# A change to a kernel

A Trainium2 kernel in raw Bass. Each change is traced through the code before it is run; then its result is given, and at the end why.

## The inputs

From the reference program:

~~~python
D_MODEL = 1024
BATCH = 1
SEQ = 128
DEPTH = 2
DEC_BATCH = 1
DEC_SEQ = 512
PAST_LEN = 128
GRID_W = 64
HEAD_DIM = 64
DIFF_HEADS = 4
DIFF_V_DIM = 2 * HEAD_DIM
MLA_HEADS = 8
MLA_Q_RANK = 256
MLA_KV_RANK = 128
MLA_NOPE_DIM = 64
MLA_ROPE_DIM = 32
MLA_QK_DIM = MLA_NOPE_DIM + MLA_ROPE_DIM
MLA_V_DIM = 64
GQA_HEADS = 8
GQA_KV_HEADS = 2
GQA_REP = GQA_HEADS // GQA_KV_HEADS
D_FF = 2816
CONV_WIDTH = 3
ROPE_BASE = 10000.0
NORM_EPS = 1e-6
Q_BLOCK = 128
N_BRANCH = 3
A_WIDTH = DIFF_HEADS * DIFF_V_DIM
B_WIDTH = MLA_HEADS * MLA_V_DIM
C_WIDTH = GQA_HEADS * HEAD_DIM
IN_SIZES = (2 * DIFF_HEADS * HEAD_DIM,
            2 * DIFF_HEADS * HEAD_DIM,
            DIFF_HEADS * DIFF_V_DIM,
            MLA_Q_RANK,
            MLA_KV_RANK + MLA_ROPE_DIM,
            GQA_HEADS * HEAD_DIM,
            GQA_KV_HEADS * HEAD_DIM,
            GQA_KV_HEADS * HEAD_DIM,
            N_BRANCH * D_MODEL)
IN_COLS = sum(IN_SIZES)
~~~

The reference program's inputs, by name, type and shape:

~~~text
x_prompt: float32 [1, 128, 1024]
x_sample: float32 [1, 512, 1024]
c: float32 [1, 1024]
cache_diff_k: float32 [1, 2, 128, 2, 4, 64]
cache_diff_v: float32 [1, 2, 128, 4, 128]
cache_mla_ckv: float32 [1, 2, 128, 128]
cache_mla_kpe: float32 [1, 2, 128, 32]
cache_gqa_k: float32 [1, 2, 128, 2, 64]
cache_gqa_v: float32 [1, 2, 128, 2, 64]
c_ctx: float32 [1024]
w_ada: float32 [2, 1024, 6144]
b_ada: float32 [2, 6144]
norm_mix: float32 [2, 1024]
w_in: float32 [2, 1024, 5792]
diff_qk_norm: float32 [2, 2, 64]
diff_lambda: float32 [2, 4, 64]
diff_out_norm: float32 [2, 128]
mla_q_norm: float32 [2, 256]
w_mla_q_up: float32 [2, 256, 768]
mla_kv_norm: float32 [2, 128]
w_mla_kv_up: float32 [2, 128, 1024]
mla_qk_norm: float32 [2, 2, 96]
gqa_qk_norm: float32 [2, 2, 64]
w_branch_a: float32 [2, 512, 1024]
w_branch_b: float32 [2, 512, 1024]
w_branch_c: float32 [2, 512, 1024]
w_o: float32 [2, 1024, 1024]
norm_ffn: float32 [2, 1024]
w_up: float32 [2, 1024, 5632]
conv_w: float32 [2, 3, 5632]
conv_b: float32 [2, 5632]
w_down: float32 [2, 2816, 1024]
~~~

## The kernel

This version passes the check below. Parts that the changes do not touch are left out, as marked.

~~~python
import functools
import math
from contextlib import ExitStack
import numpy as np
import concourse.bass as bass
from concourse import mybir
F32 = mybir.dt.float32
F32R = mybir.dt.float32r
ALU = mybir.AluOpType
ACT = mybir.ActivationFunctionType
AX = mybir.AxisListType
ds = bass.ds
P = 128
D, DEPTH, SEQ, DEC, PAST = 1024, 2, 128, 512, 128
# ... lines 15 to 25 left out
KD = D // P
# ... lines 27 to 30 left out
SUB = 1024
# ... lines 32 to 36 left out
NGAIN = 834
# ... lines 38 to 53 left out
def build_plan():
    plan = []
# ... lines 56 to 61 left out
        plan.append(dict(step=kind, l=at["l"], **k))
# ... lines 63 to 109 left out
        add(kind, sub=count["gemm"] % 2, **k)
# ... lines 111 to 221 left out
    def item(kind, width, groups, gains, rope, tile, **k):
        it = dict(kind=kind, width=width, groups=groups, gains=gains, rope=rope, tile=tile, bank=tile, **k)
# ... lines 224 to 227 left out
    def turn(it, other):
        at["turned"] = bank = other if at["turned"] == 5 else 5
        add("turn", it=it, bank=bank)
# ... lines 231 to 233 left out
    def accs(its, late, of=(3, 4)):
        for i, it in enumerate(its):
            for x, at_i in zip(late, of):
                if i == at_i:
                    turn(x, 7)
            add("acc", it=it)
    def chunk(w, first, prev, late=(), cache=None):
        accs(prev, late)
        for s in range(4):
            gemm("tm", w=w, s=s, first=first, after_norm=first and w == 512)
            for it in prev[2 * s:2 * s + 2]:
                add("tick", it=it)
            if s == 2 and prev:
                add("flush")
            if s == 1 and cache is not None:
                turn_cache(cache)
            for it in prev[max(0, 2 * s - 3):2 * s - 1] if s in (1, 2) else ():
                turn(it, 7)
        return prev[3:]
    def finish(its, gates, late=()):
        early = 3 if late else 5
        accs(its[0:early], ())
        for i, it in enumerate(its[0:3 if late else 4]):
            if i == 2 and not late:
                prefetch(2)
            add("tick", it=it)
        gate()
        for it in late:
            turn(it, 7)
        if late:
            accs(its[3:], ())
            add("tick", it=its[3])
        turn(its[0], 4)
        quarters = [part for _ in range(gates - 1) for _, part in quarter_gates()]
        for i, it in enumerate(its[1:]):
            if i == 1:
                add("tick", it=its[4])
                add("flush")
            for part in quarters[i * (gates - 1):(i + 1) * (gates - 1)]:
                part()
            turn(it, 4)
    def attention(br, pairs, fill, hooks={}, left=(), spread=2, ends=()):
        seq = []
        for i, p in enumerate(pairs):
# ... lines 278 to 280 left out
        for i, c in enumerate(seq):
# ... lines 282 to 289 left out
        for i in range(cycles):
            for step in hooks.get(i - len(seq), ()):
# ... lines 292 to 295 left out
            if i < len(seq):
                add("score", turned=bool(left) and i in (1, 2), **seq[i])
# ... lines 298 to 312 left out
            for _, part in ends[{0: slice(0, 2), 1: slice(2, 3)}.get(i - len(seq) + 1, slice(0))]:
# ... lines 314 to 348 left out
    def head(l, left):
# ... lines 350 to 357 left out
        if l:
            prefetch(1)
            plan.extend(left[:1])
# ... lines 361 to 363 left out
            add("norm", which=0, bank=6, of=2)
# ... lines 365 to 369 left out
            add("apply", which=0, ks=range(2), kept=False)
            prefetch(2)
            add("next_mod")
            add("apply", which=0, ks=range(2, 6), kept=False)
    def mixers(more):
        aq = [item("aq", 512, [(0, 8, HD)], [G_DQ], "h" if t else None, t) for t in range(NT)]
        ak = [item("ak", 512, [(0, 8, HD)], [G_DK], "h" if t else None, t) for t in range(NT)]
        if at["l"]:
            add("cache", b=0)
            for s in range(4):
                if s == 2:
                    add("apply", which=0, ks=range(6, KD), kept=False)
# ... lines 382 to 408 left out
        add("tick", it=cached)
        add("flush")
        for s in range(4):
            gemm("tm", w=BW, s=s, first=True, after_norm=False)
            if s == 0:
                at["turned"] = 4
                turn(cached, 4)
        finish(bq, 2)
        for half in range(2):
# ... lines 418 to 427 left out
            for i, it in enumerate(its):
# ... lines 429 to 434 left out
                add("tick", it=it)
# ... lines 436 to 439 left out
                if i >= 3:
                    turn(its[i - 3], 4)
                if i == 8:
                    prefetch(2)
            add("flush")
# ... lines 445 to 453 left out
            attention("B", range(2 * half, 2 * half + 2), [ada_steps] * (4 + (3 - half) * more) + [split_steps] * half,
                      spread=-half, ends=ends if half else (),
                      left=[lambda it=it: turn(it, 4) for it in its[-3:]])
# ... lines 457 to 467 left out
        attention("C", range(NH), [quarter_gates] * 4,
                  {-14: [dict(kind="load_gains", of=at["l"] + 1)], -5: [dict(kind="gains", of=at["l"] + 1)]} if more else {})
        ada_turn()
        assert count["ada"] == (len(ADA_ORDER) if not more else ADA_TAIL[0] - len(ADA_NEXT))
        add("mod", part=1, of=at["l"])
        if more:
            add("mod", part=0, of=at["l"] + 1)
        branch(2)
    def fm_steps(kind, width, k):
        def unit(s, a, **first):
            out = [dict(step="unit", src=kind, slot=s, a=a, of=k["l"], **k)]
            for j in range(2):
                out.append(dict(step="split", l=k["l"], slot=s, sub=j, off=j * width, width=width, last=j == 1,
# ... lines 481 to 491 left out
    def first_up(before, **k):
        assert not pending and count["gemm"] == count["split"]
# ... lines 494 to 497 left out
        plan.append(u[0])
        for i in (1, 3):
            plan.append(dict(u[i], sub=u[i]["sub"] + 2))
        u = over(1, 1, 0)
        plan.append(u[0])
        plan.extend(before)
        add("up_both", nf=n)
        plan.extend(u[2:] + over(0, 2, 1))
        add("loop", n=n // 2 - 2, body=over(1, 3, 2) + over(0, 4, 3))
        plan.extend(over(1, n - 1, n - 2))
        count["unit"] += n
        return fm_left("up", n, k)
    def fm_units(kind, n, width, before, between=(), lag=0, early=(), **k):
        assert not pending and count["gemm"] == count["split"]
# ... lines 512 to 518 stand in the diff
        return fm_left(kind, n, k)
    def ffn(l):
        last = [dict(step="merge", l=l, b=2, k=KD // 2 - 1)]
        last += [dict(step="msplit", l=l, ks=(i, i + 1), later=KD - 2 - i) for i in (KD - 4, KD - 2)]
        left = fm_units("wo", KD // 2, SUB, [], lag=2, early=last, between=[dict(step="zero", l=l, what="wo"), dict(step="load_tail", l=l)], l=l)
        def step(kind, **k):
            return dict(step=kind, l=l, **k)
        def tails(kind, js):
            return [step(kind, i=i) for i in js]
        def stats(js):
            return [step("stat", i=i, src=(None, 0, 1)[i], bank=6, last=i == 2) for i in js]
        own, next_split = left[:1], [dict(step="split", l=l, slot=1, sub=0, off=0, width=SUB, last=False, cols=None, early=True)]
        norm2 = stats([0]) + tails("tail", [0]) + stats([1, 2]) + [step("norm", which=1, bank=6, of=3)]
        norm2 += next_split + tails("tail", [1, 2]) + [step("spread", which=1, unread=0)] + tails("tail", [3]) + tails("tail_turn", range(4))
        norm2 += [step("apply", which=1, ks=range(KD), kept=False), step("tail_mod")]
        for f0, nf in FPARTS:
            if f0:
                left = fm_units("up", nf, SUB, left, lag=1, l=l, f0=f0, nf=nf)
                add("zero", what="down")
            else:
                left = first_up(own + norm2, l=l, f0=f0, nf=nf)
            left = fm_units("down", KD, nf // 2 * P, left, lag=2, l=l, f0=f0, nf=nf, squares=f0 > 0 and l + 1 < DEPTH)
# ... lines 541 to 549 left out
    plan.extend(left)
    assert count["gate"] == 3 * KD * DEPTH and count["ada"] == len(ADA_ORDER)
    look_back(plan)
    return plan
def look_back(plan):
# ... lines 555 to 558 left out
    for s in plan:
# ... lines 560 to 563 left out
        elif k == "unit":
            s["lo_back"] = splits - used[s["slot"]]
            s["after"] = reader.get(s["slot"])
            reader[s["slot"]] = s["src"]
        elif k == "split":
            s["ahead"] = 0 if s.get("early") else splits - gemms
            splits += 1
            used[s["slot"]] = splits
        elif k == "norm":
            normed = applied
        elif k == "apply":
            applied += len(s["ks"])
        if k in ("tm", "gate", "branch", "wo", "up", "down"):
# ... lines 577 to 591 left out
        elif k == "tick":
# ... lines 593 to 596 left out
        elif k == "turn":
            s["item_back"] = len(ticks) - 1 - ticks.index(id(s["it"]))
def signals(s):
    k = s["step"]
    it = s.get("it")
    if k == "load_params":
        return dict(rows_loaded=16 * 7)
    if k == "load_gains":
        return dict(gains_loaded=16 * 7)
    if k == "params":
        return dict(rows_turned=1, par_ready=1)
    if k == "gains":
        return dict(gain_ready=3, lam_step=5, lam_exp=1)
# ... lines 610 to 614 left out
        return dict(ropes_loaded=32)
    if k == "keep":
        return dict(nrs_kept=1)
    if k == "mod_pair":
        return dict(mod_ready=3)
    if k == "ada_row":
        return dict(pair3_read=1)
    if k == "ada_turn":
        return dict(ada_done=1)
    if k == "load_next":
        return dict(tail_full=16 * len(ADA_NEXT))
    if k == "next_mod":
        return dict(mod_ready=2)
    if k == "load_tail":
        return dict(tail_full=16 * len(ADA_TAIL))
    if k == "tail":
        return dict(tail_summed=1, tail_read=1)
    if k == "tail_turn":
        return dict(ada_done=1)
    if k == "tail_mod":
        return dict(mod_ready=1)
    if k == "mod":
        return dict(mod_ready=2)
    if k == "norm":
        return dict(sums_read=1, nrs_ready=1, diag_ready=NT)
    if k == "stat":
        return dict(stat_done=int(s["last"]))
    if k == "up_both":
        return dict(sub_done=2)
    if k == "spread":
        return dict(bc_done=1)
    if k == "apply":
        return dict.fromkeys(("hf_ready", "hhi_ready", "hlo_ready", *(() if s["kept"] else ("xn_done",))), len(s["ks"]))
    if k == "xn":
        return dict(xn_done=len(s["ks"]))
    if k == "split":
        return dict(hi_ready=1, lo_ready=1)
    if k == "tm":
        return dict(sub_done=1, acc_done=NT - 1 if s["s"] == 3 else 0)
    if k == "ada":
        return dict(ada_summed=1)
    if k in ("gate", "branch", "wo", "up", "down"):
        return dict(sub_done=1, **(dict(pair3_read=1) if k == "gate" else {}))
    if k == "cache":
        return dict(cache_loaded=48 if s["b"] == 0 else 32)
    if k == "turnc":
        return dict(t_done=1, t_copied=1)
# ... lines 662 to 664 left out
        return dict(sub_done=1, pair3_read=1) if s["whole"] else dict(half_done=1, pair3_read=1)
    if k == "acc":
        out = dict(acc_copied=1)
        if it["tile"] == 0:
            out["ctx_out"] = {"av": 16, "ck": 16, "bq": 32}.get(it["kind"], 0)
        return out
    if k == "tick":
# ... lines 672 to 674 left out
        return dict(out, item_ready=1)
    if k == "turn":
        out = dict(t_done=1, t_copied=1)
        if it["tile"] == 0:
            out["ctx_out"] = {"ak": 32, "ck": 16}.get(it["kind"], 0)
        return out
    if k == "upmm":
        return dict(up_done=1)
    if k == "score":
        if s["q"] == 0:
            return dict(cscore_done=1, cmax_ready=1, csub_ready=1)
        return dict(score0_done=1, score1_done=1, max_ready=2)
    if k == "expo":
        return dict(cexp_done=1) if s["q"] == 0 else dict(exp_done=2)
# ... lines 689 to 691 left out
        return dict(rden_done=2, p_ready=1) if s["br"] == "A" else dict(rden_done=2, p_ready=2)
    if k == "turnp":
        return dict(pt_done=1, **({"ptd_copied": 1} if s["j"] == 1 else {"pta_copied": 1}))
    if k == "values":
        return dict(av_done=1, av_read=1 if s["last"] else 0)
    if k == "osq":
        return dict(osq_ready=2)
    if k == "ostat":
        return dict(osum_ready=2, oeps_ready=1, omean_ready=1, ors_ready=1, o_scaled=2)
    if k == "oturn":
        return dict(oturn_done=2, o_normed=2)
    if k == "osplit":
        return dict(ohi_ready=4, olo_ready=4)
    if k == "merge":
        return dict(fm_read=2, mg_ready=2 if s["b"] else 0)
    if k == "msplit":
        return dict(mhi_ready=len(s["ks"]), mlo_ready=len(s["ks"]))
    if k == "zero":
        return dict(zeroed=1)
    if k == "wo_out":
        return dict(fm_read=2, sq_ready=2)
    if k == "down_out":
        return dict(fm_read=1, sq_ready=int(s["squares"]))
    if k == "wo_out2":
        return dict(sq_added=2)
    if k == "down_out2":
        return dict(sq_added=int(s["squares"]))
    if k == "up_out":
        return dict(v_ready=2, tap_done=2, fm_read=2)
    if k == "up_out2":
        return dict(silu_done=1, prod_ready=1, ahi_ready=1, alo_ready=1)
    return {}
def total(plan):
    out = {}
    for s in plan:
        for name, n in (total(s["body"]) if s["step"] == "loop" else signals(s)).items():
            out[name] = out.get(name, 0) + n * (s["n"] if s["step"] == "loop" else 1)
# ... lines 729 to 732 left out
class Count:
    def __init__(self):
        self.n, self.turn, self.per_turn = {}, 0, {}
    def __call__(self, name, more=0):
        v = self.n.get(name, 0) + more + (0 if name in DMA_SEMS else CREDIT)
        if self.per_turn.get(name, 0):
            v = v + self.turn * self.per_turn[name]
        return v
    def past(self, s, times=1):
        for name, n in (total(s["body"]) if s["step"] == "loop" else signals(s)).items():
            self.n[name] = self.n.get(name, 0) + n * times
DMA_SEMS = {"tail_full", "ropes_loaded", "rows_loaded", "gains_loaded", "raw_full0", "raw_full1", "cache_loaded", "ctx_out",
            *(f"ada_full{u}" for u in range(ADA_FIRST // 2))}
def walk(eng, plan, wanted, emit, count):
    for s in plan:
        if s["step"] == "loop":
            if any(x["step"] in wanted for x in s["body"]):
                with eng.Fori(0, s["n"]) as turn:
                    count.turn, count.per_turn = turn, total(s["body"])
                    before = dict(count.n)
# ... lines 753 to 756 left out
                    count.n, count.turn, count.per_turn = before, 0, {}
# ... lines 758 to 774 left out
def program(nc, x_ctx, x_lat, c_lat, cache_dk, cache_dv, cache_ckv, cache_kpe, cache_gk, cache_gv, c_ctx,
# ... lines 776 to 780 left out
    with ctx:
# ... lines 782 to 801 left out
        gains = sb("gains", [P, NGAIN])
        lam2, lame, neglam, dgain = sb("lam2", [P, 2]), sb("lame", [P, 2]), sb("neglam", [P, 1]), sb("dgain", [P, 1])
        mod = sb("mod", [P, DEPTH, 6 * KD, 2])
# ... lines 805 to 839 left out
        (ahi, alo, va, vg, adaw, room, used, adaN) = over(ffn, [("adaw", [P, ADA_FIRST // 2, 2 * SUB], F32)], [("mixroom", [P, size], F32)],
                                                    [("ffn_used", [P, past], F32), ("adaN", [P, len(ADA_NEXT), 2 * SUB], F32)])
# ... lines 842 to 850 left out
        early = vB[:, :, :, :].rearrange("p a b c -> p (a b c)")
# ... lines 852 to 893 left out
        sems = {n: ctx.enter_context(nc.semaphore(n)) for n in list(TOTAL) +
# ... lines 895 to 897 left out
        S = sems
        block = ctx.enter_context(nc.Block())
        @block.sync
        def _(sp):
# ... lines 902 to 909 left out
            if True:
# ... lines 911 to 924 left out
                def load_gains(s):
                    at = functools.partial(of_layer, s=s)
                    sp.wait_ge(S["item_ready"], n("item_ready"))
                    for g, x, k in ((G_DQ, at(diff_qk_norm).rearrange("l a b -> l (a b)"), 2 * HD),
# ... lines 929 to 932 left out
                        sp.dma_start(gains[:, g:g + k], x.to_broadcast([P, k])).then_inc(S["gains_loaded"], 16)
# ... lines 934 to 949 left out
                def load_next(s):
                    sp.wait_ge(S["alo_ready"], n("alo_ready"))
# ... lines 952 to 1012 left out
                do = dict(load_tail=load_tail, load_next=load_next, load_first=load_first, load_ropes=load_ropes, unit=load_unit, load_params=load_params, load_gains=load_gains)
# ... lines 1014 to 1020 left out
        def _(pe):
# ... lines 1022 to 1034 left out
            if True:
# ... lines 1036 to 1079 left out
                def tail(s):
                    i = s["i"]
                    pe.wait_ge(S["tail_full"], n("tail_full"))
                    pe.wait_ge(S["fm_read"], n("fm_read", -2))
# ... lines 1084 to 1107 left out
                def stat(s):
                    if s["i"] == 0:
                        pe.wait_ge(S["sq_added"], n("sq_added"))
                        pe.wait_ge(S["fm_read"], n("fm_read", -2))
# ... lines 1112 to 1129 left out
                def tm_hi(sub, w, k, kt, made):
                    wh, wl = whi[:, sub, k * w:(k + 1) * w], wlo[:, sub, k * w:(k + 1) * w]
                    pe.wait_ge(S["hhi_ready"], n(*made))
                    if kt == 0:
                        pe.wait_ge(S["fm_read"], n("fm_read"))
# ... lines 1135 to 1153 left out
                def tm(s):
# ... lines 1155 to 1164 left out
                    for t in (4, 0, 1, 2, 3) if s["s"] == 0 and s["first"] else range(NT):
                        if s["s"] == 0:
                            if s["first"]:
                                pe.wait_ge(S["fm_read"], n("fm_read", (-1, -1, 0, 0, -2)[t]))
# ... lines 1169 to 1211 left out
                def branch(s):
# ... lines 1213 to 1219 left out
                    for j in range(2):
                        i = 2 * s["k"] + j
                        if i >= 3:
                            pe.wait_ge(S["fm_read"], n("fm_read", j - 2))
# ... lines 1224 to 1226 left out
                def fm_waits(s, lag):
                    pe.wait_ge(S["fm_read"], n("fm_read", -(s["lag"] if s["first"] else lag)))
# ... lines 1229 to 1255 left out
                def down(s):
                    sub_waits(s)
                    half = s["nf"] // 2
                    if s["first"] and s["sub"] == 0:
                        pe.wait_ge(S["alo_ready"], n("alo_ready", -half))
                    fm_waits(s, 1)
                    feature_tile(2 * s["s"], s["sub"], range(s["sub"] * half, (s["sub"] + 1) * half), P, 0, ahi, alo,
                                 first=s["sub"] == 0, last=s["sub"] == 1, base=s["sub"] * half,
                                 made="alo_ready" if s["first"] and s["sub"] else None).then_inc(S["sub_done"], 1)
                def turnc(s):
                    pe.wait_ge(S["cache_loaded"], n("cache_loaded"))
                    pe.wait_ge(S["fm_read"], n("fm_read", -2))
# ... lines 1268 to 1271 left out
                def turn(s):
# ... lines 1273 to 1314 left out
                def score(s):
# ... lines 1316 to 1336 left out
                    for m, j in steps:
# ... lines 1338 to 1342 left out
                        if j:
                            mm.then_inc(S[f"score{m}_done"], 1)
                def turnp(s):
# ... lines 1346 to 1351 left out
                    for i, (m, c) in enumerate(prob_turns(s)[j]):
# ... lines 1353 to 1397 left out
                do = dict(params=params, tail=tail, tail_turn=tail_turn, ada=ada, ada_turn=ada_turn, stat=stat, spread=spread, tm=tm, tm_part=tm_part, up_both=up_both, gate_part=gate_part, gate_quarter=gate_quarter, gate=gate, branch=branch, wo=wo, up=up, down=down,
                          turnc=turnc, turn=turn, upmm=upmm, score=score, turnp=turnp, values=values, oturn=oturn)
                walk(pe, PLAN, do, lambda s: do[s["step"]](s), n)
            for t in range(NT):
                for j in range(2):
                    if t == j == 0:
                        pe.wait_ge(S["fm_read"], TOTAL["fm_read"] + CREDIT)
# ... lines 1405 to 1411 left out
        def _(act):
# ... lines 1413 to 1424 left out
            if True:
# ... lines 1426 to 1429 left out
                def gains_(s):
# ... lines 1431 to 1434 left out
                def norm(s):
                    if s["which"]:
                        act.wait_ge(S["ctx_out"], n("ctx_out"))
                def tail(s):
                    act.wait_ge(S["tail_summed"], n("tail_summed", 1))
                    act.activation(tail_unit(s["i"], s.get("next"))[:, 0:256], tail_bank(s["i"], s.get("next"))[:, 0:256], ACT.Copy).then_inc(S["tail_read"], 1)
                def squares(f, slot, j):
                    act.wait_ge(S["fm_read"], n("fm_read", j + 1))
                    act.wait_ge(S["sq_added"], n("sq_added"))
                    act.activation(nsq[:, slot:slot + 1, :], xT[:, ds(f, 1), :], ACT.Square, scale=D ** -0.5).then_inc(S["sq_ready"], 1)
                def wo_out(s):
                    for j in range(2):
                        squares((n.turn * 2 + s["a"]) * 2 + j, j, j)
                def down_out(s):
                    if s["squares"]:
                        squares(n.turn * 2 + s["a"], s["s"], 0)
                def apply(s):
                    w = s["which"]
                    act.wait_ge(S["mod_ready"], n("mod_ready"))
                    for i, k in enumerate(s["ks"]):
                        h = hf[:, k % 4, :]
                        act.wait_ge(S["xn_done"], n("xn_done", i + 1 - (len(s["ks"]) if s["kept"] else 0)))
                        def modulated(out):
                            for j, (a, b) in enumerate(((0, SEQ), (SEQ, T))):
                                ins = act.activation(out[:, a:b], h[:, a:b], ACT.Identity, scale=scale[:, s["l"], w, k, j:j + 1],
                                                     bias=mod[:, s["l"], 3 * KD * w + k, j:j + 1])
# ... lines 1461 to 1468 left out
                def split(s):
# ... lines 1470 to 1475 left out
                def acc(s):
                    it = s["it"]
                    kind, t = it["kind"], it["tile"]
                    kt = key_tile(it)
                    if t == 0 and n.n.get("ctx_out"):
# ... lines 1481 to 1529 left out
                    else:
# ... lines 1531 to 1533 left out
                        act.activation(heads[:, :, NOPE:QK], kpe[:, t, :].unsqueeze(1).to_broadcast([P, 4, ROPE]), ACT.Copy)
                        act.activation(vB[:, t, :, :], kv[:, :, NOPE:], ACT.Copy).then_inc(S["acc_copied"], 1)
                def tick(s):
# ... lines 1537 to 1541 left out
                def turn(s):
                    it = s["it"]
                    kind, t, k = it["kind"], it["tile"], key_tile(it)
# ... lines 1545 to 1550 left out
                    else:
                        out = {"aq": lambda: qA[:, :, q], "ak": lambda: kA[:, :, k], "cq": lambda: qC[:, :, q],
                               "ck": lambda: kC[:, k], "bc": lambda: ckvT[:, k],
                               "up": lambda: (qB[0:QK, :, q] if it.get("q") else kB[0:QK, :, k])}[kind]()
                        src = {"ck": turned[:, 0, :], "bc": turned[:, 0, :], "up": turned[0:QK, :, :]}.get(kind, turned)
# ... lines 1556 to 1571 left out
                def gate(s):
                    act.wait_ge(S["sub_done"], n("sub_done", 1))
                    act.wait_ge(S["fm_read"], n("fm_read"))
                    act.wait_ge(S["mg_ready"], n("mg_ready"))
                    act.activation(gate_slot(s["b"], s["g"]), run(3), ACT.Tanh, scale=0.5).then_inc(S["pair3_read"], 1)
                def gate_quarter(s):
                    if s["ks"][0]:
                        done = "sub_done" if s["whole"] else "half_done"
                        act.wait_ge(S[done], n(done, 1))
                        act.wait_ge(S["fm_read"], n("fm_read"))
# ... lines 1582 to 1640 left out
                    act.wait_ge(S["av_read"], n("av_read"))
                    for k in range(4):
                        if s["b"] == 0:
                            act.wait_ge(S["o_normed"], n("o_normed", k + 1 - NH))
                        act.activation(ohi[:, k, :], oT[:, k, :], ACT.Copy).then_inc(S["ohi_ready"], 1)
                def msplit(s):
                    act.wait_ge(S["mg_ready"], n("mg_ready", -s["later"]))
                    for k in s["ks"]:
                        act.activation(hhi[:, k, :], merged[:, k, :], ACT.Copy, scale=0.5).then_inc(S["mhi_ready"], 1)
                def up_out(s):
# ... lines 1651 to 1663 stand in the diff
                       .then_inc(S["ahi_ready"], 1)
                do = dict(params=params, tail=tail, gains=gains_, warm=warm, norm=norm, wo_out=wo_out, down_out=down_out, apply=apply, split=split, acc=acc, tick=tick, turn=turn, turnc=turnc, gate=gate, gate_quarter=gate_quarter, expo=expo,
                          turnp=turnp, osq=osq, oturn=oturn, osplit=osplit, msplit=msplit, up_out=up_out,
                          up_out2=up_out2, cache=cache)
                walk(act, PLAN, do, lambda s: do[s["step"]](s), n)
            act.wait_ge(S["sq_added"], TOTAL["sq_added"] + CREDIT)
            for i in range(2 * NT):
                act.wait_ge(S["y_turned"], i + 1)
                act.activation(xin[:, i // 2, i % 2 * 512:(i % 2 + 1) * 512], bank(i % 4), ACT.Copy).then_inc(S["y_copied"], 1)
        @block.vector
        def _(dve):
# ... lines 1675 to 1683 left out
            if True:
                n = Count()
                def gains_(s):
                    dve.wait_ge(S["gains_loaded"], n("gains_loaded"))
                    for g, w, by in ((G_DQ, HD, HD ** -0.5), (G_GQ, HD, HD ** -0.5), (G_MQ, QK, QK ** -0.5)):
                        dve.tensor_scalar(gains[:, g:g + w], gains[:, g:g + w], by, None, ALU.mult).then_inc(S["gain_ready"], 1)
                    dve.tensor_tensor(lamv[:, 0, :], lamv[:, 0, :], lamv[:, 1, :], ALU.mult).then_inc(S["lam_step"], 1)
                    dve.tensor_tensor(lamv[:, 2, :], lamv[:, 2, :], lamv[:, 3, :], ALU.mult).then_inc(S["lam_step"], 1)
# ... lines 1692 to 1694 left out
                    dve.scalar_tensor_tensor(out=neglam[:, :], in0=lame[:, 1:2], scalar=gains[:, G_LC:G_LC + 1],
                                             in1=lame[:, 0:1], op0=ALU.subtract, op1=ALU.subtract).then_inc(S["lam_step"], 1)
                    dve.wait_ge(S["par_ready"], n("par_ready"))
                    dve.tensor_tensor(dgain[:, :], PT[:, s["of"], P_DN:P_DN + 1], gains[:, G_LC + 1:G_LC + 2], ALU.mult)\
                       .then_inc(S["lam_step"], 1)
                def diagonals(signal):
                    for t in range(NT):
                        dve.tensor_scalar(diag[:, t, :], ident[:, :], nrstd[:, t:t + 1], None, ALU.mult).then_inc(S[signal], 1)
# ... lines 1703 to 1705 left out
                def modulation(s):
# ... lines 1707 to 1710 left out
                    dve.tensor_tensor(mod[:, of, a:b, :], bank(6)[:, c:c + 2 * (b - a)].rearrange("p (t j) -> p t j", j=2),
                                      PT[:, of, a:b].unsqueeze(2).to_broadcast([P, b - a, 2]), ALU.add).then_inc(S["mod_ready"], 1)
# ... lines 1713 to 1715 left out
                    dve.scalar_tensor_tensor(out=scale[:, of, s["part"], 0:m, :], in0=mod[:, of, t:t + m, :], scalar=1.0,
                                             in1=PT[:, of, g:g + m].unsqueeze(2).to_broadcast([P, m, 2]),
                                             op0=ALU.add, op1=ALU.mult).then_inc(S["mod_ready"], 1)
                    dve.wait_ge(S["mod_ready"], n("mod_ready", 2))
                def tail_mod(s):
                    l, t, m = s["l"], 2 * ADA_TAIL[0], 2 * len(ADA_TAIL)
                    dve.wait_ge(S["ada_done"], n("ada_done"))
                    dve.tensor_tensor(mod[:, l, t:t + m, :], tail_bank(3)[:, TAIL_AT:TAIL_AT + 2 * m].rearrange("p (t j) -> p t j", j=2),
                                      PT[:, l, t:t + m].unsqueeze(2).to_broadcast([P, m, 2]), ALU.add).then_inc(S["mod_ready"], 1)
                def next_mod(s):
# ... lines 1726 to 1728 left out
                    dve.tensor_tensor(mod[:, l, t:t + m, :], bank(5)[:, TAIL_AT:TAIL_AT + 2 * m].rearrange("p (t j) -> p t j", j=2),
                                      PT[:, l, t:t + m].unsqueeze(2).to_broadcast([P, m, 2]), ALU.add).then_inc(S["mod_ready"], 1)
                    dve.wait_ge(S["mod_ready"], n("mod_ready", 1))
                    dve.scalar_tensor_tensor(out=scale[:, l, 0, k:k + m, :], in0=mod[:, l, t:t + m, :], scalar=1.0,
                                             in1=PT[:, l, P_NM + k:P_NM + k + m].unsqueeze(2).to_broadcast([P, m, 2]),
                                             op0=ALU.add, op1=ALU.mult).then_inc(S["mod_ready"], 1)
                    dve.wait_ge(S["mod_ready"], n("mod_ready", 2))
                def mod_pair(s):
# ... lines 1737 to 1739 left out
                    for part in range(2):
                        t = KD * part + 2 * j
                        dve.tensor_tensor(mod[:, 0, t:t + 2, :], bank(6)[:, ADA_AT + 2 * t:ADA_AT + 2 * t + 4].rearrange("p (t j) -> p t j", j=2),
                                          PT[:, 0, t:t + 2].unsqueeze(2).to_broadcast([P, 2, 2]), ALU.add).then_inc(S["mod_ready"], 1)
                    dve.wait_ge(S["mod_ready"], n("mod_ready", 2))
                    dve.scalar_tensor_tensor(out=scale[:, 0, 0, 2 * j:2 * j + 2, :], in0=mod[:, 0, KD + 2 * j:KD + 2 * j + 2, :], scalar=1.0,
                                             in1=PT[:, 0, P_NM + 2 * j:P_NM + 2 * j + 2].unsqueeze(2).to_broadcast([P, 2, 2]),
                                             op0=ALU.add, op1=ALU.mult).then_inc(S["mod_ready"], 1)
                def keep(s):
# ... lines 1749 to 1752 left out
                def ada_row(s):
# ... lines 1754 to 1759 left out
                def norm(s):
# ... lines 1761 to 1765 left out
                    else:
                        dve.tensor_scalar(nmean[:, :], nmean[:, :], 1.0 / D, EPS, ALU.mult, ALU.add).then_inc(S["sums_read"], 1)
                    dve.wait_ge(S["nrs_ready"], n("nrs_ready", 1))
                    diagonals("diag_ready")
                def times_rstd(k, by):
                    dve.tensor_tensor(hf[:, k % 4, :].rearrange("p (a c) -> p a c", a=2),
                                      xT[:, k, :].rearrange("p (a c) -> p a c", a=2), by, ALU.mult)\
                       .then_inc(S["xn_done"], 1)
                def xn(s):
                    dve.wait_ge(S["nrs_kept"], n("nrs_kept"))
                    for i, k in enumerate(s["ks"]):
# ... lines 1777 to 1779 left out
                def apply(s):
                    dve.wait_ge(S["bc_done"], n("bc_done"))
                    ks = s["ks"]
                    def correct(i):
# ... lines 1784 to 1786 left out
                        dve.tensor_tensor(hlo[:, k, :], hf[:, k % 4, :], hhi[:, k, :].bitcast(F32), ALU.subtract)\
                           .then_inc(S["hlo_ready"], 1)
                    for i, k in enumerate(ks):
# ... lines 1790 to 1797 left out
                def split(s):
                    dve.wait_ge(S["hi_ready"], n("hi_ready", 1))
                    src, dst = sub_views(s)
                    dve.tensor_tensor(dst(wlo), src, dst(whi).bitcast(F32), ALU.subtract).then_inc(S["lo_ready"], 1)
                to_norm, to_finish = [], []
                def finish():
                    if to_finish:
# ... lines 1805 to 1808 left out
                        dve.tensor_tensor(tc, x, cs[0], ALU.mult).then_inc(S["cos_done"], 1)
# ... lines 1810 to 1812 left out
                def apply_norm():
                    if to_norm:
# ... lines 1815 to 1818 left out
                        if few_heads(it):
                            for g, (c, nh, dh) in zip(it["gains"], it["groups"]):
                                for h in range(nh):
                                    x = st[:, c + h * dh:c + (h + 1) * dh]
                                    ins = dve.scalar_tensor_tensor(out=x, in0=x, scalar=rstd[:, par, h0 + h:h0 + h + 1],
                                                                   in1=gains[:, g:g + dh], op0=ALU.mult, op1=ALU.mult)
# ... lines 1825 to 1829 left out
                        for c, nh, dh in it["groups"]:
                            x = st[:, c:c + nh * dh].rearrange("p (h d) -> p h d", h=nh)
                            ins = dve.tensor_tensor(x, x, rstd[:, par, h0:h0 + nh].unsqueeze(2).to_broadcast([P, nh, dh]), ALU.mult)
# ... lines 1833 to 1835 left out
                        for g, (c, nh, dh) in zip(it["gains"], it["groups"]):
                            x = st[:, c:c + nh * dh].rearrange("p (h d) -> p h d", h=nh)
                            ins = dve.tensor_tensor(x, x, gains[:, g:g + dh].unsqueeze(1).to_broadcast([P, nh, dh]), ALU.mult)
# ... lines 1839 to 1841 left out
                def tick(s):
# ... lines 1843 to 1852 left out
                    for c, nh, dh in it["groups"]:
                        dve.tensor_scalar(smean[:, par, h0:h0 + nh], ssum[:, par, h0:h0 + nh], 1.0 / dh, EPS,
                                          ALU.mult, ALU.add).then_inc(S["ms_done"], 1)
# ... lines 1856 to 1859 left out
                def flush(s):
# ... lines 1861 to 1863 left out
                def score(s):
                    slot = s["n"] % 2 * 2
                    if s["q"] == 0:
# ... lines 1867 to 1870 left out
                        most = cmax[:, :].rearrange("p (m i) -> p m i", m=2).unsqueeze(3).to_broadcast([P, 2, 2, P])
                        dve.tensor_tensor(prob[:, slot, 0:4 * P].rearrange("p (m i c) -> p m i c", m=2, c=P), four, most, ALU.subtract).then_inc(S["csub_ready"], 1)
                        return
                    for m in range(2):
                        dve.wait_ge(S[f"score{m}_done"], n(f"score{m}_done", 1))
                        dve.tensor_reduce(negmax[:, slot + m:slot + m + 1], run(m), AX.X, ALU.max, negate=True)\
                           .then_inc(S["max_ready"], 1)
                def soft(s):
                    a = s["n"] % 2 * 2
                    if s["q"] == 0:
                        four = prob[:, a, 0:4 * P].rearrange("p (j c) -> p j c", c=P)
                        dve.wait_ge(S["cexp_done"], n("cexp_done"))
                        if s["br"] == "A":
# ... lines 1884 to 1889 left out
                            dve.scalar_tensor_tensor(out=crden[:, 2:4], in0=oden[:, 0, p:p + 2, 0], scalar=neglam[:, 0:1],
                                                     in1=crden[:, 0:2], op0=ALU.mult, op1=ALU.mult).then_inc(S["crden_done"], 1)
                            dve.wait_ge(S["crden_done"], n("crden_done", 2))
                            dve.tensor_tensor(four[:, 2:4, :], four[:, 2:4, :], crden[:, 2:4].unsqueeze(2).to_broadcast([P, 2, P]),
                                              ALU.mult).then_inc(S["p1_done"], 1)
# ... lines 1895 to 1901 left out
                        dve.tensor_tensor(four, four, crden[:, :].unsqueeze(2).to_broadcast([P, 4, P]), ALU.mult).then_inc(S["p_ready"], 1)
                        return
                    if s["br"] == "A":
# ... lines 1905 to 1908 left out
                        dve.scalar_tensor_tensor(out=rden[:, a + 1:a + 2], in0=oden[:, 0, p, q:q + 1], scalar=neglam[:, 0:1],
                                                 in1=rden[:, a:a + 1], op0=ALU.mult, op1=ALU.mult).then_inc(S["rden_done"], 1)
                        dve.wait_ge(S["rden_done"], n("rden_done", 2))
                        dve.scalar_tensor_tensor(out=prob[:, a, :], in0=prob[:, a + 1, :], scalar=rden[:, a + 1:a + 2],
                                                 in1=prob[:, a, :], op0=ALU.mult, op1=ALU.add).then_inc(S["p_ready"], 1)
                        return
                    for m in (0, 1):
# ... lines 1916 to 1918 left out
                        dve.tensor_scalar(prob[:, a + m, :], prob[:, a + m, :], rden[:, a + m:a + m + 1], None, ALU.mult)\
# ... lines 1920 to 1937 left out
                def ostat(s):
                    d = oden[:, 0, 2 * s["p"]:2 * s["p"] + 2, :]
                    dve.scalar_tensor_tensor(out=orstd[:, :].rearrange("p (j t) -> p j t", j=2), in0=d, scalar=EPS, in1=d, op0=ALU.mult, op1=ALU.mult)\
# ... lines 1941 to 1947 left out
                    dve.scalar_tensor_tensor(out=omean[:, :], in0=omean[:, :], scalar=1.0 / VD,
                                             in1=orstd[:, :], op0=ALU.mult, op1=ALU.add)\
                       .then_inc(S["omean_ready"], 1)
                    dve.wait_ge(S["ors_ready"], n("ors_ready", 1))
                    for j in range(2):
                        x = by_tile(oS, 2 * s["p"] + j)
                        dve.tensor_tensor(x, x, orstd[:, j * NT:(j + 1) * NT].unsqueeze(2).to_broadcast([P, NT, P]), ALU.mult)\
                           .then_inc(S["o_scaled"], 1)
                def osplit(s):
                    for k in range(4):
                        dve.wait_ge(S["ohi_ready"], n("ohi_ready", k + 1))
                        dve.tensor_tensor(olo[:, k, :], oT[:, k, :], ohi[:, k, :].bitcast(F32), ALU.subtract)\
                           .then_inc(S["olo_ready"], 1)
                def merge(s):
                    dve.wait_ge(S["sub_done"], n("sub_done"))
                    dve.wait_ge(S["pair3_read"], n("pair3_read"))
                    for j in range(2):
                        i = 2 * s["k"] + j
                        g = gate_slot(s["b"], i)
                        dve.scalar_tensor_tensor(out=g if s["b"] else merged[:, i, :], in0=g, scalar=1.0, in1=run(i % 3),
                                                 op0=ALU.add, op1=ALU.mult).then_inc(S["fm_read"], 1)
                def msplit(s):
                    for i, k in enumerate(s["ks"]):
                        dve.wait_ge(S["mhi_ready"], n("mhi_ready", i + 1))
                        dve.scalar_tensor_tensor(out=hlo[:, k, :], in0=merged[:, k, :], scalar=0.5,
                                                 in1=hhi[:, k, :].bitcast(F32), op0=ALU.mult, op1=ALU.subtract)\
                           .then_inc(S["mlo_ready"], 1)
                def residual(f, pair, m0, l):
                    for j, (a, b) in enumerate(((0, SEQ), (SEQ, T))):
                        x = xT[:, ds(f, 1), a:b]
                        ins = dve.scalar_tensor_tensor(out=x, in0=run(pair, a, b).unsqueeze(1), scalar=mod[:, l, ds(f + m0, 1), j],
                                                       in1=x, op0=ALU.mult, op1=ALU.add)
                    ins.then_inc(S["fm_read"], 1)
# ... lines 1981 to 1987 left out
                def add_squares(slots):
                    for j, slot in enumerate(slots):
# ... lines 1990 to 1994 left out
                def down_out2(s):
                    if s["squares"]:
                        add_squares((s["s"],))
                def wo_out(s):
                    dve.wait_ge(S["sub_done"], n("sub_done"))
                    for j in range(2):
                        residual((n.turn * 2 + s["a"]) * 2 + j, 2 - 2 * s["s"] + j, 2 * KD, s["l"])
                def down_out(s):
                    dve.wait_ge(S["sub_done"], n("sub_done"))
                    dve.wait_ge(S["mod_ready"], n("mod_ready"))
# ... lines 2005 to 2026 stand in the diff
                walk(dve, PLAN, do, lambda s: do[s["step"]](s), n)
        @block.gpsimd
        def _(pool):
            pool.memset(cpad[:, :, :], 0.0).then_inc(S["pads_clear"], 1)
            pool.memset(add4[:, :], 0.0).then_inc(S["pads_clear"], 1)
            pool.memset(ones[:, :], 1.0).then_inc(S["const_set"], 1)
            pool.memset(mhalf[:, :], -0.5).then_inc(S["const_set"], 1)
            pool.memset(epsc[:, :], EPS).then_inc(S["const_set"], 1)
            for name in TOTAL:
                if name not in DMA_SEMS:
# ... lines 2037 to 2039 left out
            if True:
                n = Count()
                def norm(s):
# ... lines 2043 to 2045 left out
                def sine():
                    if to_turn:
# ... lines 2048 to 2053 left out
                        pool.tensor_tensor(ts[:, :, 0:half], x[:, :, half:], sn[:, :, 0:half], ALU.mult)
                        pool.tensor_tensor(ts[:, :, half:], x[:, :, 0:half], sn[:, :, half:], ALU.mult).then_inc(S["sin_ready"], 1)
                def tick(s):
# ... lines 2057 to 2063 left out
                        to_turn.append((it, n("gained", 1), n("item_ready")))
                def flush(s):
                    sine()
                def ostat(s):
                    pool.wait_ge(S["omean_ready"], n("omean_ready", 1))
                    pool.tensor_tensor(orstd[:, :], omean[:, :], mhalf[:, :], ALU.pow).then_inc(S["ors_ready"], 1)
                def merge(s):
                    if s["b"]:
                        for j in range(2):
                            i = 2 * s["k"] + j
                            pool.wait_ge(S["fm_read"], n("fm_read", j + 1))
# ... lines 2075 to 2080 stand in the diff
                    pool.wait_ge(S["ahi_ready"], n("ahi_ready", 1))
                    u = ds(n.turn * 2 + s["a"], 1)
                    pool.tensor_tensor(alo[:, u, :], a.unsqueeze(1), ahi[:, u, :].bitcast(F32), ALU.subtract)\
                        .then_inc(S["alo_ready"], 1)
                do = dict(norm=norm, tick=tick, flush=flush, ostat=ostat, merge=merge, up_out2=up_out2)
                walk(pool, PLAN, do, lambda s: do[s["step"]](s), n)
_INS = ["x_prompt", "x_sample", "c", "cache_diff_k", "cache_diff_v", "cache_mla_ckv", "cache_mla_kpe", "cache_gqa_k",
        "cache_gqa_v", "c_ctx", "w_ada", "b_ada", "norm_mix", "w_in", "diff_qk_norm", "diff_lambda", "diff_out_norm",
        "mla_q_norm", "w_mla_q_up", "mla_kv_norm", "w_mla_kv_up", "mla_qk_norm", "gqa_qk_norm", "w_branch_a",
        "w_branch_b", "w_branch_c", "w_o", "norm_ffn", "w_up", "conv_w", "conv_b", "w_down"]
_OUTS = [(1, SEQ, D), (1, DEC, D), (1, DEPTH, SEQ, 2, NH, HD), (1, DEPTH, SEQ, NH, VD), (1, DEPTH, SEQ, KVR),
# ... lines 2092 to 2103 left out
def kernel(**inputs):
# ... lines 2105 to 2115 left out
        args.append(nc.dram_tensor(name, a.shape, F32, kind="ExternalInput").ap())
    for i, shape in enumerate(_OUTS):
# ... lines 2118 to 2121 left out
~~~

## The check

Each version is built for the chip and then run in the instruction-level simulator with its race detector on. The run must end, and the outputs must be finite and agree with the reference within bounds. A version can fail by a data race, a semaphore race, a deadlock, NaN or inf, wrong values, a read of memory that it has not written, or a refusal by the build. The simulator fills memory that was never written with NaN and refuses most reads of bytes that still belong to an earlier tile.

## Change 1, to the kernel above

~~~diff
--- before.py
+++ after.py
@@ -512,7 +512,11 @@
         count["unit"] += count["unit"] % 2
         unit, over = fm_steps(kind, width, k)
         u = unit(0, 0, lag=lag)
-        plan.extend(u[:2] + list(early) + before[:1] + u[3:4] + before[1:] + list(between) + [u[2], u[4]])
+        if kind == "down":
+            before = [dict(x, own=True) for x in before]
+            plan.extend(u[:2] + u[3:4] + before + list(between) + [u[2], u[4]])
+        else:
+            plan.extend(u[:2] + list(early) + before[:1] + u[3:4] + before[1:] + list(between) + [u[2], u[4]])
         add("loop", n=n // 2 - 1, body=over(1, 1, 0) + over(0, 2, 1))
         plan.extend(over(1, n - 1, n - 2))
         count["unit"] += n
@@ -1651,13 +1655,13 @@
                     u = n.turn * 2 + s["a"] + s["f0"]
                     act.wait_ge(S["sub_done"], n("sub_done"))
                     act.wait_ge(S["alo_ready"], n("alo_ready", -1))
-                    for j, v in enumerate((va, vg)):
+                    for j, v in ((1, vg), (0, va)):
                         act.activation(v[:, s["s"], :], run(2 * s["s"] + j), ACT.Identity,
                                        scale=PT[:, s["l"], ds(u + (P_W + 44 + j * FT), 1)],
                                        bias=PT[:, s["l"], ds(u + (P_CB + j * FT), 1)])\
                            .then_inc(S["v_ready"], 1)
                 def up_out2(s):
-                    act.wait_ge(S["fm_read"], n("fm_read"))
+                    act.wait_ge(S["fm_read"], n("fm_read", -1))
                     act.activation(vg[:, s["s"], :], vg[:, s["s"], :], ACT.Silu).then_inc(S["silu_done"], 1)
                     act.wait_ge(S["prod_ready"], n("prod_ready", 1))
                     act.activation(ahi[:, ds(n.turn * 2 + s["a"], 1), :], va[:, s["s"], :].unsqueeze(1), ACT.Copy)\
@@ -2005,22 +2009,34 @@
                     residual(n.turn * 2 + s["a"], 2 * s["s"], 5 * KD, s["l"])
                 def up_out(s):
                     u = n.turn * 2 + s["a"] + s["f0"]
-                    for j, v in enumerate((va, vg)):
+                    for i, (j, v) in enumerate(((1, vg), (0, va))):
                         v = v[:, s["s"], :]
                         pair = 2 * s["s"] + j
-                        dve.wait_ge(S["v_ready"], n("v_ready", j + 1))
+                        dve.wait_ge(S["v_ready"], n("v_ready", i + 1))
                         for a, b in ((0, SEQ), (SEQ, T)):
                             ins = dve.scalar_tensor_tensor(out=v[:, a + 1:b], in0=run(pair, a, b - 1),
                                                            scalar=PT[:, s["l"], ds(u + (P_W + j * FT), 1)], in1=v[:, a + 1:b],
                                                            op0=ALU.mult, op1=ALU.add)
                         ins.then_inc(S["tap_done"], 1)
-                        dve.wait_ge(S["tap_done"], n("tap_done", j + 1))
+                        dve.wait_ge(S["tap_done"], n("tap_done", i + 1))
                         for a, b in ((0, SEQ), (SEQ, T)):
                             ins = dve.scalar_tensor_tensor(out=v[:, a:b - 1], in0=run(pair, a + 1, b),
                                                            scalar=PT[:, s["l"], ds(u + (P_W + 88 + j * FT), 1)], in1=v[:, a:b - 1],
                                                            op0=ALU.mult, op1=ALU.add)
                         ins.then_inc(S["fm_read"], 1)
-                do = dict(gains=gains_, ada_row=ada_row, tail_mod=tail_mod, next_mod=next_mod, mod=modulation, mod_pair=mod_pair, keep=keep, norm=norm, xn=xn, apply=apply, split=split, tick=tick, flush=flush, score=score,
+                def up_out2(s):
+                    if not s.get("own"):
+                        return
+                    dve.wait_ge(S["alo_ready"], n("alo_ready"))
+                    dve.wait_ge(S["fm_read"], n("fm_read"))
+                    dve.wait_ge(S["silu_done"], n("silu_done", 1))
+                    a = va[:, s["s"], :]
+                    dve.tensor_tensor(a, a, vg[:, s["s"], :], ALU.mult).then_inc(S["prod_ready"], 1)
+                    dve.wait_ge(S["ahi_ready"], n("ahi_ready", 1))
+                    u = ds(n.turn * 2 + s["a"], 1)
+                    dve.tensor_tensor(alo[:, u, :], a.unsqueeze(1), ahi[:, u, :].bitcast(F32), ALU.subtract)\
+                       .then_inc(S["alo_ready"], 1)
+                do = dict(up_out2=up_out2, gains=gains_, ada_row=ada_row, tail_mod=tail_mod, next_mod=next_mod, mod=modulation, mod_pair=mod_pair, keep=keep, norm=norm, xn=xn, apply=apply, split=split, tick=tick, flush=flush, score=score,
                           soft=soft, turnp=turnp, values=values, ostat=ostat, osplit=osplit, merge=merge,
                           msplit=msplit, zero=zero, wo_out=wo_out, wo_out2=wo_out2, down_out=down_out,
                           down_out2=down_out2, up_out=up_out)
@@ -2075,6 +2091,9 @@
                             pool.tensor_tensor(merged[:, i, :], merged[:, i, :], gate_slot(s["b"], i), ALU.add)\
                                 .then_inc(S["mg_ready"], 1)
                 def up_out2(s):
+                    if s.get("own"):
+                        return
+                    pool.wait_ge(S["fm_read"], n("fm_read"))
                     pool.wait_ge(S["silu_done"], n("silu_done", 1))
                     a = va[:, s["s"], :]
                     pool.tensor_tensor(a, a, vg[:, s["s"], :], ALU.mult).then_inc(S["prod_ready"], 1)
~~~

### Trace

1. Hunks, in order.
- `fm_units`: for `kind == "down"` the order becomes `u[:2] + u[3:4] + before + between + [u[2], u[4]]`, with each `before` step copied with `own=True`; other kinds keep their order.
- ACT `up_out`: writes `vg` from run `2*s+1` first, then `va` from run `2*s`; `v_ready`.
- ACT `up_out2`: the `fm_read` wait drops by 1 before the Silu of `vg`.
- DVE `up_out`: same swap; waits `v_ready`, `tap_done` by `i + 1`.
- DVE `up_out2`: new, for `own` steps; `va`, `vg`, `ahi`, `alo`, semaphores `prod_ready`, `alo_ready`.
- DVE table: gains the name `up_out2`.
- Pool `up_out2`: returns for `own`, otherwise adds an `fm_read` wait.

2. Shape of the list `u`. `first_up` takes `u[0]` as the unit load and `for i in (1, 3)` as splits with a `sub`, so u is unit, split 0, gemm 0, split 1, gemm 1. The old order for "down" was unit, split 0, `before[:1]`, split 1, `before[1:]`, gemms. The new one is unit, split 0, split 1, all of `before`, gemms. `down` passes neither `early` nor `between`, so dropping `early` loses nothing. `before` is the return of `fm_left("up", ...)`, whose body is left out; it holds the last unit's `up_out` and `up_out2` as the use shows.

3. Does moving split 1 upset `look_back`? `s["ahead"] = ... splits - gemms` counts splits and gemms only; their mutual order is unchanged, so split 0 sees the same difference and split 1 the same. A unit's `lo_back` and `after` depend on units and splits only. An `up_out` signals `v_ready=2, tap_done=2, fm_read=2` and an `up_out2` four other names, none of which a split contributes to. The copied dicts carry no `it`, so the identity lookup for `turn` is not involved.

4. Can split 1 in front of `up_out` deadlock? ACT runs split 0, split 1, `up_out`, `up_out2`; DVE runs the low halves, then the same. A split's own waits are left out, but it can only depend on its load and on gemms already in the plan. Those are the up gemms, and `up_out` itself waits `n("sub_done")` for every one of them. The last up gemm cannot need the last `up_out`, which follows it in the plan. No cycle is formed.

5. The swap in counts. Take `fm_read` = F before an `up_out`. ACT's first Identity writes `vg` and raises `v_ready` to V+1; DVE with i=0 waits V+1 and works on `vg`, run `2*s+1`. It raises `tap_done` to T+1, waits T+1, and raises `fm_read` to F+1. Then ACT's V+2 is `va`, DVE's i=1 uses `va`, and `fm_read` becomes F+2. While DVE reads run `2*s+1`, ACT may read run `2*s`; these are separate pairs, and each run passes from ACT to DVE through `v_ready`. No shared bank arises from the swap.

6. Early Silu. At `up_out2` the count includes its own `up_out`, so `n("fm_read", -1)` is F+1 when that `up_out` is the newest reader. F+1 means the second tap of `vg` has completed, and the increment is attached to that instruction. If a later `up_out` stood in between, the wait would only be stronger. Silu touches `vg` alone, while DVE is on `va`. Ordered.

7. Who else relied on Silu implying F+2? Pool's product reads `va`. The new `pool.wait_ge(S["fm_read"], n("fm_read"))` waits for F+2, so the last tap of `va` is complete. `vg` is covered by `silu_done`. ACT's Copy of `va` into `ahi` waits `prod_ready`, which follows the product. All three readers are covered.

8. Does a waiter on `fm_read` rely on `va` being counted before `vg`? The PE overwrites run `2*s+j` of unit u-2 when it computes unit u. `fm_waits` uses `-(s["lag"] if s["first"] else lag)`. First down unit: lag 2 with the last `up_out` in `before`, so the wait is F, excluding both increments of slot 1; down writes run 0, read by earlier units. The first up unit of the second part: lag 1, excluding one `down_out` of run 2; runs 0 and 1 are complete. For later up units, with `up_out(u-1)` ahead of the gemm, the count is 2u and a lag of 2 demands both reads of unit u-2, order irrelevant. The argument that `up` passes is left out. Only a lag of 3 for its first half would become unsafe, since the last increment that it demands is now that of `vg`. The printed lines do not show such a lag; this remains the open point.

9. Down unit 1 writes run 2, with lag 1 after one `down_out`: count F+2+1-1 = F+2. Both last up reads are complete, whichever came first.

10. New DVE code, waits. Let N be the units in the part; the own step is unit N-1, an odd slot 1. `n("alo_ready")` covers units 0..N-2, all Pool's; `n("fm_read")` covers both taps, so DVE's read of its own `va` writes is behind a semaphore, as the Trainium skill's VectorE page requires because the DRAIN does not protect a read after write. `silu_done` +1 covers `vg`. The product then raises `prod_ready`; ACT copies to `ahi`; DVE waits `ahi_ready` +1 and subtracts. ACT's wait on `prod_ready` already puts the product before the subtraction.

11. Legality and index. `tensor_tensor` on DVE with SBUF inputs `va`, `vg`, both tiles starting at partition 0: the quadrants agree. `a.unsqueeze(1)` and `ahi[:, u, :].bitcast(F32)` repeat the shapes that Pool uses. Outside loops `count.turn` is 0, so `u` is `s["a"]`. The DVE `split` writes its residue in the same form.

12. Two engines now raise `prod_ready` and `alo_ready`. Can DVE's increment overtake Pool's? DVE waits until Pool has raised `alo_ready` for unit N-2, which follows ACT's wait on `prod_ready` for that unit and Pool's own increment. So ACT's wait for unit N-2 cannot be met by DVE. In the other direction, Pool's next `up_out2` needs Silu of a later up unit, which needs that unit's gemm. PE issues it after the down gemms, and these wait on `alo_ready` by `made="alo_ready"` up to the part's last unit. The increments therefore come in one order only.

13. ACT's `n("alo_ready", -1)` in the first `up_out` of the next part would be met by Pool's N-1 already, but the down gemms put the DVE increment before its `sub_done` too. For the slot reuse inside a part, it covers unit u-2, whose product and subtraction precede `alo_ready`.

14. Cycle test of the own step: DVE waits Silu; ACT's Silu waits F+1 from the earlier DVE `up_out`; ACT waits `prod_ready`; DVE then waits `ahi_ready`. Each wait points to an instruction whose predecessors are free. Pool's units 0..N-2 need only earlier ACT and DVE work. No hang.

15. Loops. Body steps have no `own`, so DVE returns at once, while Pool works. `signals` gives the same totals for both routes. Pool's added wait inside the loop uses the per-turn count of `fm_read`, 2 per `up_out`, on trip 0 and later alike, resolved by `Count`.

16. Buffer overlays. `load_next` waits `alo_ready` in full, and the later mixer room follows the down gemms, which wait for DVE's last read of `va`. The moved engine leaves no access after its signal.

17. Weighing. The riskiest new access is the Pool or DVE read of `va` after a Silu that no longer waits for it; the added full `fm_read` wait closes it. The two-engine semaphores are closed by DVE's `alo_ready` wait. The one residue is the unseen lag in `up`. The forecast is that the version passes.

Verdict before the run: it passes the check (chance of passing: 82 in 100).

### Result

The version passed the check. It also gave the right result on a Trainium2 chip.

## Why change 1 passed

A near version failed with a semaphore race:

~~~text
SemaphoreRace: DVE (I-21444) increments semaphore 195:alo_ready from 15 to 16 and is not ordered after PE (I-7240)'s wait for it >= 15, which can be met by Pool (I-24638) (incremented it to 15) and also by this update: on hardware the wait may pass after either.
~~~

From that version to this one:

~~~diff
--- before.py
+++ after.py
@@ -2028,4 +2028,5 @@
                     if not s.get("own"):
                         return
+                    dve.wait_ge(S["alo_ready"], n("alo_ready"))
                     dve.wait_ge(S["fm_read"], n("fm_read"))
                     dve.wait_ge(S["silu_done"], n("silu_done", 1))
~~~

The riskiest point is the handover of `alo_ready` between two engines. For a part's last unit, marked `own=True`, DVE now raises it in place of Pool. Pool still raises it for the units before.

Without a link, DVE's own waits do not order it behind Pool's last subtraction. `silu_done` and `fm_read` concern ACT and DVE's taps, and `ahi_ready` comes from ACT. `prod_ready` is safe anyway, since ACT passes its wait for Pool's product before it issues the own unit's Silu. Pool's subtraction into `alo`, however, only needs `ahi_ready` and may still be running.

The near version lacked just `dve.wait_ge(S["alo_ready"], n("alo_ready"))`. Its message names PE's wait for `alo_ready` >= 15, which Pool's increment to 15 or DVE's could meet. That PE wait is likely one that `made="alo_ready"` asks of `feature_tile`, whose body is left out: 15 is one short of the count after the own unit, while the wait printed in `down` asks for `half` fewer. The message names no source line. Passing on DVE's increment, PE could read a slice of `alo` that Pool had not finished.

With the line, DVE cannot increment before Pool's count is in, so 15 can only be Pool's and 16 only DVE's. The rule that an increment which a wait does not count must be ordered after that wait, or after the increments that it counts, is the one behind the message. In the kernel before the change, Pool alone raised `alo_ready`, in its own order.

The trace in hindsight. The forecast was right. Step 12 decided it: "DVE waits until Pool has raised `alo_ready` for unit N-2", so "The increments therefore come in one order only". It tested ACT's wait and the down gemms; the message shows the exposed party to be PE. Step 4 rested on a guess about left-out split waits, step 8 on an unprinted lag for `up`, and steps 12 and 16 on the left-out body of `feature_tile`. The pass settles the lag doubt of step 8 and the deadlock question of step 4 for this plan; the correct chip run agrees.

To carry over. When the last of a series of semaphore increments moves to another engine, check that the new engine's increment is ordered after the old engine's increments of that same semaphore, or after each wait that counts them, and test this against every waiter, the PE included.
